# A change to a kernel

A Trainium2 kernel in raw Bass. Each change is traced through the code before it is run; then its result is given, and at the end why.

## The inputs

From the reference program:

~~~python
D_MODEL = 1024
BATCH = 1
SEQ = 128
DEPTH = 1
DEC_BATCH = 1
DEC_SEQ = 2048
PAST_LEN = 128
GRID_W = 64
D_MIX = D_MODEL
D_RNN = D_MIX // 2
D_HY = D_MIX - D_RNN
N_RNN_HEADS = 8
RNN_HEAD_DIM = D_RNN // N_RNN_HEADS
RG_CONV_W = 4
RG_C = 8.0
HY_CONV_W = 3
HY_ORDER = 2
HY_BANDS = 16
HY_EMB = 1 + 2 * HY_BANDS
HY_FH = 64
HY_DECAY_TARGET = 1e-2
HY_DECAY_PCT_SHORT = 0.3
HY_DECAY_PCT_LONG = 1.5
D_FF = ((8 * D_MODEL // 3 + 127) // 128) * 128
FFN_CONV_W = 3
D_IN = 2 * D_RNN + 3 * D_HY
N_MOD = 6
EPS = 1e-6
kernel_name = 'hymba_rglru_hyena_prefix_dit_step'
~~~

The reference program's inputs, by name, type and shape:

~~~text
x_prompt: float32 [1, 128, 1024]
x_sample: float32 [1, 2048, 1024]
state_rglru: float32 [1, 1, 2, 512]
c: float32 [1, 1024]
c_ctx: float32 [1024]
w_ada: float32 [1, 1024, 6144]
b_ada: float32 [1, 6144]
g_norm1: float32 [1, 1024]
g_norm2: float32 [1, 1024]
w_in: float32 [1, 1024, 2560]
rg_conv_w: float32 [1, 4, 512]
rg_conv_b: float32 [1, 512]
rg_gate_w: float32 [1, 2, 2, 8, 64, 64]
rg_gate_b: float32 [1, 2, 2, 512]
rg_a: float32 [1, 2, 512]
hy_conv_w: float32 [1, 3, 1536]
hy_conv_b: float32 [1, 1536]
hf_w1: float32 [1, 33, 64]
hf_b1: float32 [1, 64]
hf_w2: float32 [1, 64, 64]
hf_b2: float32 [1, 64]
hf_w3: float32 [1, 64, 2048]
hf_freq: float32 [1, 2, 64]
hy_bias: float32 [1, 2, 512]
g_rnn_out: float32 [1, 512]
g_hy_out: float32 [1, 512]
w_out: float32 [1, 1024, 1024]
w_up: float32 [1, 1024, 5632]
ffn_conv_w: float32 [1, 3, 3, 2816]
ffn_conv_b: float32 [1, 2816]
w_down: float32 [1, 2816, 1024]
g_final: float32 [1024]
~~~

## The kernel

This version passes the check below. Parts that the changes do not touch are left out, as marked.

~~~python
import math
from contextlib import ExitStack
import numpy as np
import concourse.bass as bass
from concourse import mybir
from concourse.alu_op_type import AluOpType as ALU
F32 = mybir.dt.float32
F32R = mybir.dt.float32r
ACT = mybir.ActivationFunctionType
P = 128
D_MODEL = 1024
KM = D_MODEL // P
SEQ_LAT, SEQ_CTX = 2048, 128
T = SEQ_LAT + SEQ_CTX
# ... lines 15 to 22 left out
HY_FH = 64
# ... lines 24 to 30 left out
NB = len(TOKEN_BLOCKS)
CTX_AT = SEQ_LAT
TT = T // P
POS_LAT, POS_CTX = 2 * SEQ_LAT, 2 * SEQ_CTX
POS = POS_LAT + POS_CTX
POS_HALF = POS // 2
# ... lines 37 to 46 left out
LAT, CTX = 0, 1
# ... lines 48 to 54 left out
PAD_AT_LAT, PAD_AT_CTX = 2, 2 + SEQ_LAT + 3
# ... lines 56 to 59 left out
    def __init__(self, engine, sem, start=0):
        self.engine, self.sem, self.start, self.n = engine, sem, start, 0
    def done(self, instruction):
        self.n += 1
        instruction.then_inc(self.sem, 1)
    def wait(self):
        self.engine.wait_ge(self.sem, self.start + self.n)
# ... lines 67 to 72 stand in the diff
        "whole": sb(tag + "_w_whole", [P, KM, P], F32),
        "hi": sb(tag + "_w_hi", [P, 2, KM, P], F32R),
        "lo": sb(tag + "_w_lo", [P, 2, KM, P], F32R),
        "loaded": sem(f"{tag}_w_loaded"),
# ... lines 77 to 80 left out
def weight_split(nc, pool, wb, n, u, first=False, free=None):
# ... lines 82 to 87 left out
                            ALU.subtract).then_inc(wb["ready"], 1)
ADA_CHUNKS, MLP_SLOTS = ADA_EARLY // 512, 4
HOME_AFTER = 4 * CT + 2
LAST_PARTS = [(2, [(0, 1000, 0)]), (4, [(1000, 1880, 1000)]),
# ... lines 92 to 97 stand in the diff
    return t[:, :SEQ_LAT].rearrange("p (a h b) -> p h a b", h=2, b=32)[:, h]
def in_proj(nc, sem, d, keep):
    with ExitStack() as ctx:
        def sb(name, shape, dt=F32):
            return ctx.enter_context(nc.sbuf_tensor(name, shape, dt))
        def psum(name, shape, dt=F32):
            return ctx.enter_context(nc.psum_tensor(name, shape, dt))
        xh_first, xl_first = (sb(q + "_first", [P, DIRECT, KM, P], F32R) for q in ("xh", "xl"))
        padded = sb("padded", [P, PAD_LEN])
        result = sb("in_result", [P, T])
        shared, x = keep["home"][:, :3 * T], keep["home"][:, 3 * T:]
# ... lines 109 to 117 left out
        with ExitStack() as lent:
            def borrowed(name, shape):
                return lent.enter_context(nc.sbuf_tensor(name, shape, F32))
            wada = borrowed("wada", [P, ADA_CHUNKS, KM, 512])
            ada_rows = borrowed("ada_rows_early", [P, 2, 512])[:, 0]
            feats, hidden = borrowed("feats", [P, POS_HALF]), borrowed("hidden", [P, POS_HALF])
            angle, turns = borrowed("angle", [P, MLP_SLOTS, 512]), borrowed("turns", [P, MLP_SLOTS, 512])
# ... lines 125 to 148 left out
        forward_h, decay, backward_h = (shared[:, j * T:(j + 1) * T] for j in range(3))
# ... lines 150 to 174 left out
        home_loaded = sem("hy_home_loaded")
# ... lines 176 to 194 left out
        with nc.Block() as block:
            @block.sync
            def _(sp):
# ... lines 198 to 217 left out
                for half in range(2):
                    at = half * HY_FH
                    to, of = slice(at, at + HY_FH), slice(half * POS_HALF, half * POS_HALF + POS_HALF)
                    sp.dma_start(w1[at:at + HY_EMB, to], d["mlp_w1"]).then_inc(mlp_loaded, 16)
                    sp.dma_start(w2[to, to], d["mlp_w2"]).then_inc(mlp_loaded, 16)
                    sp.dma_start(feats[at:at + HY_EMB], d["feats"][:, of]).then_inc(feats_loaded, 16)
# ... lines 224 to 239 left out
                for half in range(2):
                    sp.dma_start(d["hidden"][:, half * POS_HALF:half * POS_HALF + POS_HALF],
                                 hidden[half * HY_FH:half * HY_FH + HY_FH]).then_inc(hidden_stored, 16)
                for t in range(12, TT):
                    load_row(t)
                for n in range(N_IN):
# ... lines 246 to 257 left out
                    if n == HOME_AFTER:
                        sp.wait_ge(filled, FILLED["hyena"])
                        sp.dma_start(keep["decay"][:], d["decay"][0]).then_inc(home_loaded, 16)
                        sp.dma_start(keep["w3"][:], d["mlp_w3"][0]).then_inc(home_loaded, 16)
# ... lines 262 to 270 stand in the diff
                        sp.dma_start(x[:], d["pre"][pre_slot("y", ct)]).then_inc(y_loaded, 16)
                sp.wait_ge(state_done, 2 * CT)
                sp.dma_start(d["states"], states[:]).then_inc(states_stored, 16)
                sp.wait_ge(part_ready, len(LAST_PARTS) - 1)
# ... lines 275 to 282 left out
                sp.wait_ge(home_loaded, 16 * 7)
            @block.scalar
            def _(act):
                def evict(n):
# ... lines 287 to 301 left out
                    for b, (s, w) in enumerate(TOKEN_BLOCKS):
                        act.wait_ge(wb["block_done"], n * NB + b + 1)
                        for at, width, m in segments(s, w):
                            to = at + (PAD_AT_LAT if m == LAT else PAD_AT_CTX - CTX_AT)
# ... lines 306 to 308 left out
                def gates(ct, direction):
# ... lines 310 to 315 left out
                    for gate in range(2):
                        at = gb0 + (2 * direction + gate) * CT + ct
                        for b, (s, w) in enumerate(TOKEN_BLOCKS):
                            n = gate_number(ct, direction, gate, b)
                            act.wait_ge(gate_mm, n + 1)
                            if gate == 0:
                                to = root[:, s:s + w]
                            elif direction == 0:
                                to = gated_x[:, s:s + w]
                            else:
                                to = gate_i[:, b % 2, :w]
# ... lines 327 to 334 left out
                    nc.scalar.activation(decay, root, ACT.Exp, scale=keep["nsp8"][:, at:at + 1]).then_inc(decay_done, 1)
# ... lines 336 to 378 left out
                def evict_first(i):
                    u, b = FIRST_UNITS[i]
                    s, w = TOKEN_BLOCKS[b]
                    bank = banks[:, i % NB]
                    act.wait_ge(wb["block_done"], i + 1)
                    if u:
                        nc.scalar.activation(result[:, s:s + w], bank[:, :w], ACT.Copy).then_inc(bank_free, 1)
                        return
                    for at, width, m in segments(s, w):
                        to = at + (PAD_AT_LAT if m == LAT else PAD_AT_CTX - CTX_AT)
# ... lines 389 to 443 left out
            def _(dve):
                own = Steps(dve, tap_done)
                def convolve_last(n):
                    kind, tile = UNITS[n]
                    dve.wait_ge(result_stored, 16 * stores_before(n))
                    for part, (evicted, spans) in enumerate(LAST_PARTS):
                        dve.wait_ge(bank_free, n * NB + evicted)
                        for tap in range(1, 4):
# ... lines 452 to 462 left out
                            if tap < 3:
                                own.done(last)
                                own.wait()
# ... lines 466 to 469 left out
                def convolve(n):
                    kind, tile = UNITS[n]
                    channel, first_tap, y = (tile, 0, x) if kind == "x" else (CT + tile, 1, result)
                    dve.wait_ge(bank_free, n * NB + NB if n else FIRST_UNITS.index((0, NB - 1)) + 1)
# ... lines 474 to 478 left out
                    for tap in range(first_tap, 4):
# ... lines 480 to 493 left out
                        if tap < 3:
                            own.done(last)
                            own.wait()
# ... lines 497 to 526 left out
                def softplus():
                    own = Steps(dve, dve_step)
# ... lines 529 to 534 left out
                    own.wait()
                    own.done(nc.vector.reciprocal(work[:, 3, :], work[:, 2, :]))
                    own.wait()
                    own.done(nc.vector.tensor_tensor(work[:, 2, :], work[:, 1, :], work[:, 3, :], ALU.mult))
                    own.wait()
                    own.done(nc.vector.tensor_tensor(work[:, 3, :], work[:, 2, :], work[:, 2, :], ALU.mult))
                    own.done(nc.vector.memset(work[:, 4, :], 1.0 / 19))
                    own.wait()
                    for odd in range(17, 0, -2):
                        own.done(nc.vector.tensor_tensor(work[:, 4, :], work[:, 4, :], work[:, 3, :], ALU.mult))
                        own.wait()
                        own.done(nc.vector.tensor_scalar(work[:, 4, :], work[:, 4, :], 1.0 / odd, None, ALU.add))
                        own.wait()
# ... lines 548 to 550 left out
                    own.wait()
                    own.done(nc.vector.tensor_tensor(work[:, 5, :], work[:, 5, :], work[:, 4, :], ALU.add))
                    own.wait()
                    own.done(nc.vector.tensor_scalar(keep["sp4"][:], work[:, 5, :], RG_C / 2, None, ALU.mult))
                    own.done(nc.vector.tensor_scalar(keep["nsp8"][:], work[:, 5, :], -RG_C, None, ALU.mult))
                    own.wait()
# ... lines 557 to 665 left out
            def _(pool):
# ... lines 667 to 676 left out
                for cleared in (w1, w2, feats):
# ... lines 678 to 684 left out
                for n, (layer, b) in enumerate(flat):
# ... lines 686 to 689 left out
                        weight_split(nc, pool, wb, n // 7, n // 7, first=True)
                for n in range(2, N_IN):
                    weight_split(nc, pool, wb, n, n % 2, free=FIRST_UNITS.index((0, NB - 1)) + 1 if n == 2 else None)
                    if n - 2 in gates_of:
# ... lines 694 to 702 stand in the diff
            def _(pe):
                def chunk(c):
                    pe.wait_ge(wada_loaded[c], 16)
                    if c:
                        pe.wait_ge(chunk_copied, c)
                    for k in range(KM):
                        group = k % 4
                        q = slice(COND_COLS * group, COND_COLS * group + COND_COLS)
                        last = pe.matmul(ada_sums[q], act_c[:, k], wada[:, c, k], start=(k < 4), stop=(k >= 4))
                    last.then_inc(chunk_done, 1)
                def mlp(n):
                    layer, b = flat[n]
                    s, w = POS_BLOCKS[b]
                    if layer == 1:
                        pe.wait_ge(sine_done, flat.index((0, b)) + 1)
                    if n >= 4:
                        pe.wait_ge(scaled, n - 3)
                    pe.matmul(banks[:, n % 4, :w], (w2 if layer else w1)[:], feats[:, s:s + w],
# ... lines 721 to 811 left out
def interleave(*lists):
    keyed = [((i + 0.5) / len(x), n, i) for n, x in enumerate(lists) for i in range(len(x))]
    return [lists[n][i] for _, n, i in sorted(keyed)]
def moved(stages, *names):
    out = []
    for stage, j in stages:
        out.append((stage, j))
        if stage in names:
            out.append((stage + "_send", j))
            if j >= 2:
                out.append((stage + "_fetch", j - 2))
            if j == 7:
                out += [(stage + "_fetch", 6), (stage + "_fetch", 7)]
    return out
def one_ahead(producer, consumer):
    return [(producer, 0)] + [x for j in range(8) for x in ((producer, j + 1), (consumer, j)) if x[1] < 8]
def numbered(stage, *which):
    return [(stage, j) for j in which]
CONV_FIRST = (numbered("turn_rows", 0, 1) + numbered("first", 0, 1) + numbered("turn_rows", 2) + numbered("first", 2, 3)
              + numbered("turn_rows", 3) + numbered("first", 4, 5, 6, 7))
CONV_MIDDLE = (numbered("second", 0, 1, 2, 3) + [x for j in range(4) for x in (("back1", j), ("second", j + 4))]
               + numbered("back1", 4, 5, 6, 7))
CONV_LAST = (numbered("turn_pairs", 0, 1, 2, 3) + numbered("back2", 0) + numbered("turn_pairs", 4, 5) + numbered("back2", 1)
             + numbered("turn_pairs", 6, 7) + numbered("back2", 2, 3))
FILTER_FIRST, FILTER_SECOND = one_ahead("taps", "f_first"), numbered("f_second", *range(8))
CONV_CHAIN = CONV_FIRST + CONV_MIDDLE + CONV_LAST
FILTER_CHAIN = FILTER_FIRST + FILTER_SECOND
BATCHES = {"turn_rows": 4, "first": 8, "second": 8, "back1": 8, "turn_pairs": 8, "back2": 4, "taps": 8, "f_first": 8, "f_second": 8,
           "ctx_turn": 1, "ctx_forward": 1, "ctx_back": 1, "ctx_taps": 1, "ctx_filter": 1,
           "ada": LATE_PER_TURN, "ada_turn": LATE_PER_TURN}
def ada(j):
    return [("ada", j), ("ada_turn", j)]
MOVED = ("first", "f_first")
# ... lines 845 to 847 left out
SEND_FIRST_AND_TAPS = moved([("bulk_first", 0)] + CONV_FIRST[:2] + FILTER_FIRST[:1] + CONV_FIRST[2:5] + FILTER_FIRST[1:2]
                            + CONV_FIRST[5:], *MOVED)
FILTER_ONCE = moved(interleave(FILTER_FIRST, [("ctx_taps", 0)]) + [("load_second", 0)], *MOVED)
WITH_FILTER = (CONV_MIDDLE[:2] + FILTER_FIRST[IN_GAP:IN_GAP + 1] + CONV_MIDDLE[2:3] + FILTER_FIRST[IN_GAP + 1:]
               + CONV_MIDDLE[3:4] + interleave(CONV_MIDDLE[4:], ada(1) + ada(2)))
LAST_HALF = ([("bulk_last", 0)] + interleave(CONV_LAST, FILTER_SECOND[:6], ada(3) + [("ctx_back", 0)])
             + interleave(FILTER_SECOND[6:], [("ctx_filter", 0)]))
def from_taps(n):
    return moved(interleave(FILTER_FIRST[n:IN_GAP], CTX_FORWARD + ada(0)) + WITH_FILTER + LAST_HALF, *MOVED)
FIRST_TURN, BOTH = from_taps(0), SEND_FIRST_AND_TAPS + from_taps(TAPS_IN_FIRST)
ONLY_CONV = moved([("ctx_turn", 0), ("ctx_forward", 0)] + ada(0) + ada(1) + [("load_w_out", 0)] + CONV_MIDDLE + ada(2)
                  + interleave(CONV_LAST, ada(3) + [("ctx_back", 0)]), *MOVED)
# ... lines 860 to 865 stand in the diff
def hyena(nc, sem, d, keep, finished):
    with ExitStack() as ctx:
        def sb(name, shape, dt=F32):
            return ctx.enter_context(nc.sbuf_tensor(name, shape, dt))
        hidden, decay, w3, f_first_t = (keep[q] for q in ("hidden", "decay", "w3", "f_first_t"))
# ... lines 871 to 873 left out
        v = sb("hy_v", [P, T])
        z = sb("hy_z", [P, T])
        gates = sb("hy_gates", [P, T])
        rows = sb("hy_rows", [P, 16, P])
        sent = sb("hy_sent", [P, 4, 4, P])
        spectrum = sb("hy_spectrum", [P, 32, P])
        spectrum_c = sb("hy_by_channel", [P, 64, 64])
        swapped = rows[:, 8:].rearrange("p (j q) c -> p j q c", q=4)
        gated = swapped.rearrange("p j q c -> p j (q c)")
        taps = spectrum_c[:, 0:16].rearrange("p (j q h) b -> p j q (h b)", j=2, q=4)
        f_sent = sb("f_sent", [P, 4, 4, P])
        f_spectrum = sb("f_spectrum", [P, 32, P])
        f_re, f_im = sb("filter_re", [P, 32, P]), sb("filter_im", [P, 32, P])
        ctx_rows, ctx_y, ctx_tmp = sb("ctx_rows", [P, P]), sb("ctx_y", [P, 2, P]), sb("ctx_tmp", [P, 2, P])
        ctx_taps, ctx_f = sb("ctx_taps", [P, 2, P]), sb("ctx_f", [P, 3, P])
        wada, ada_rows = sb("wada_late", [P, 2, KM, P]), sb("ada_rows", [P, P])
        conv_bank = ctx.enter_context(nc.psum_tensor("conv_bank", [P, 4, 512], F32))
        filter_bank = ctx.enter_context(nc.psum_tensor("filter_bank", [P, 3, 512], F32))
# ... lines 892 to 894 left out
        mm = {q: sem(f"{q}_mm") for q in BATCHES}
        out = {q: sem(f"{q}_out") for q in BATCHES}
        sent_done = [sem(f"hy_sent{i}_done") for i in range(4)]
        f_sent_done = [sem(f"f_sent{i}_done") for i in range(4)]
# ... lines 899 to 911 left out
        def each_turn(engine, batch, both=True):
# ... lines 913 to 924 left out
        with nc.Block() as block:
            @block.sync
            def _(sp):
                def load_filter_inputs(ct):
                    sp.dma_start(decay[:], d["decay"][ct]).then_inc(decay_loaded, 16)
# ... lines 930 to 939 left out
                def batch(stage, j, ct, order, turn, f_turn):
                    if stage == "first_fetch":
                        sp.wait_ge(sent_done[j % 4], sends_before("first", j, turn, f_turn) * 16 + 16)
                        sp.dma_start(spectrum[SLOT_ROWS[j]:P:8], across(d["swap_first"][j])).then_inc(spectrum_loaded, 16)
                    elif stage == "f_first_fetch":
                        sp.wait_ge(f_sent_done[j % 4], sends_before("f_first", j, turn, f_turn) * 16 + 16)
                        sp.dma_start(f_spectrum[SLOT_ROWS[j]:P:8],
                                     across(d["swap_f_first"][j])).then_inc(f_spectrum_loaded, 16)
# ... lines 948 to 960 left out
                    elif stage == "load_w_out":
                        sp.wait_ge(out["taps"], 2 * CT * 8)
# ... lines 963 to 965 left out
                    elif stage == "bulk_last" and ct + 1 < CT:
                        if order == 1:
                            load_v(ct + 1)
                        else:
                            sp.wait_ge(out["taps"], ct * 16 + 16)
# ... lines 971 to 981 left out
            def _(pe):
                def batch(stage, j, ct, order, turn, f_turn):
                    if (stage, j) in CONV_CHAIN:
                        at = CONV_CHAIN.index((stage, j))
                        bank = conv_bank[:, at % 4, :]
# ... lines 987 to 991 left out
                    elif (stage, j) in FILTER_CHAIN:
                        at = FILTER_CHAIN.index((stage, j))
                        bank = filter_bank[:, at % 3]
                        before, jb = FILTER_CHAIN[at - 3 if at >= 3 else 21 + at]
                        if at >= 3:
                            pe.wait_ge(out[before], f_turn * 8 + (jb + 1))
                            if before == "f_second":
                                pe.wait_ge(re_ready, f_turn * 9 + (jb + 2))
                        elif turn is not None:
                            pe.wait_ge(out[before], f_turn * 8 + (jb - 7))
                            if before == "f_second":
                                pe.wait_ge(re_ready, f_turn * 9 + (jb - 7))
                    four = lambda t: t.rearrange("p (q c) -> p q c", q=4)
# ... lines 1005 to 1024 left out
                    elif stage == "back1":
# ... lines 1026 to 1028 left out
                        for q in range(4):
                            g = 4 * j + q
                            last = pe.matmul(four(bank)[:, q], spectrum[:, g], back1_t[:, g], start=True, stop=True)
                    elif stage == "turn_pairs":
                        if j == 0:
                            pe.wait_ge(out["back1"], turn * 8 + 8)
                        flat = spectrum_c[:].rearrange("p r b -> p (r b)")
                        for q in range(4):
                            g = 4 * j + q
                            last = pe.transpose(four(bank)[:, q], flat[:, g:4096:32], ident[:])
                    elif stage == "back2":
                        pe.wait_ge(out["turn_pairs"], turn * 8 + 2 * j + 2)
                        for q in range(8):
                            last = pe.matmul(bank[:, 64 * q:64 * q + 64], spectrum[:, 8 * j + q], back2_t[:],
                                             start=True, stop=True)
                    elif stage == "taps":
                        if j == 0 and f_ct(order, turn, ct):
# ... lines 1046 to 1057 stand in the diff
                        if turn is None and j == 0:
                            pe.wait_ge(second_loaded, 16)
                        for q in range(4):
                            last = pe.matmul(four(bank)[:, q], second_t[:, 4 * j + q], f_spectrum[:, 4 * j + q],
                                             start=True, stop=True)
                    elif stage == "ctx_turn":
# ... lines 1064 to 1068 left out
                        last = pe.transpose(ctx_bank[:, 0, :P], (v, z)[order][:, CTX_AT:T], ident[:])
                    elif stage == "ctx_forward":
                        pe.wait_ge(out["ctx_turn"], turn + 1)
                        pe.wait_ge(out["ctx_taps"], taps_done(turn))
                        for part in range(2):
                            last = pe.matmul(ctx_bank[:, 0, P * part:P * part + P], ctx_fwd[:, 0, part], ctx_rows[:],
# ... lines 1075 to 1089 left out
                    elif stage == "ctx_filter":
                        pe.wait_ge(out["ctx_taps"], f_turn + 1)
# ... lines 1092 to 1099 left out
                    elif stage == "ada":
# ... lines 1101 to 1105 left out
                        for k in range(KM):
                            group = k % 4
                            q = slice(COND_COLS * group, COND_COLS * group + COND_COLS)
# ... lines 1109 to 1115 left out
                    last.then_inc(mm[stage], 1)
                each_turn(pe, batch)
            @block.scalar
            def _(act):
                def batch(stage, j, ct, order, turn, f_turn):
                    at = CONV_CHAIN.index((stage, j)) if (stage, j) in CONV_CHAIN else 0
                    bank = conv_bank[:, at % 4, :]
# ... lines 1123 to 1132 stand in the diff
                            act.wait_ge(out["back2"], turn * 4 + 4)
                        nc.scalar.activation(rows[:, 4 * j:4 * j + 4].rearrange("p q c -> p (q c)"), bank,
                                             ACT.Copy).then_inc(out[stage], 1)
                    elif stage == "first":
                        act.wait_ge(mm[stage], turn * 8 + j + 1)
                        if sends_before(stage, j, turn, f_turn):
                            act.wait_ge(sent_done[j % 4], sends_before(stage, j, turn, f_turn) * 16)
                        nc.scalar.activation(sent[:, j % 4].rearrange("p q c -> p (q c)"), bank,
                                             ACT.Copy).then_inc(out[stage], 1)
                    elif stage == "f_first":
                        act.wait_ge(mm[stage], f_turn * 8 + j + 1)
                        if sends_before(stage, j, turn, f_turn):
                            act.wait_ge(f_sent_done[j % 4], sends_before(stage, j, turn, f_turn) * 16)
                        nc.scalar.activation(f_sent[:, j % 4].rearrange("p q c -> p (q c)"), filtered,
                                             ACT.Copy).then_inc(out[stage], 1)
                    elif stage == "second":
                        act.wait_ge(mm[stage], turn * 8 + j + 1)
# ... lines 1150 to 1153 left out
                        to = swapped[:, j % 2].rearrange("p q c -> p (q c)")
                        nc.scalar.activation(to[0:64], bank[64:128], ACT.Copy)
                        nc.scalar.activation(to[64:128], bank[0:64], ACT.Copy).then_inc(swap_ready, 1)
                    elif stage == "back1":
                        act.wait_ge(mm[stage], turn * 8 + j + 1)
                        nc.scalar.activation(spectrum_c[:, 8 * j:8 * j + 8, :].rearrange("p r b -> p (r b)"), bank,
                                             ACT.Copy).then_inc(out[stage], 1)
                    elif stage == "f_second":
                        act.wait_ge(mm[stage], f_turn * 8 + j + 1)
                        to = f_re[:, 4 * j:4 * j + 4].rearrange("p q c -> p (q c)")
                        nc.scalar.activation(to[0:64], filtered[0:64], ACT.Copy)
                        last = nc.scalar.activation(to[64:128], filtered[0:64], ACT.Copy).then_inc(re_ready, 1)
                        if j == 0:
                            act.wait_ge(re_ready, f_turn * 9 + 1)
                            nc.scalar.activation(f_re[96:97, 0], filtered[96:97, 0:P], ACT.Copy).then_inc(re_ready, 1)
                    elif stage == "turn_pairs":
                        act.wait_ge(mm[stage], turn * 8 + j + 1)
                        nc.scalar.activation(spectrum[:, 4 * j:4 * j + 4].rearrange("p q c -> p (q c)"), bank,
                                             ACT.Copy).then_inc(out[stage], 1)
                    elif stage == "ctx_turn":
                        act.wait_ge(mm[stage], turn + 1)
                        nc.scalar.activation(ctx_rows[:], ctx_bank[:, 0, :P], ACT.Copy).then_inc(out[stage], 1)
                    elif stage == "ctx_filter":
                        act.wait_ge(mm[stage], f_turn + 1)
# ... lines 1178 to 1180 left out
                        act.wait_ge(ctx_copied, f_turn * 2 + 1)
                        nc.scalar.activation(ctx_f[0:1, 2], ctx_f[0:1, 1], ACT.Copy).then_inc(ctx_copied, 1)
                        act.wait_ge(ctx_copied, f_turn * 2 + 2)
                        nc.scalar.activation(ctx_f[0:1, 1], ctx_f[0:1, 1], ACT.Copy, scale=0.0).then_inc(out[stage], 1)
                    elif stage == "ada":
                        act.wait_ge(mm[stage], turn * LATE_PER_TURN + j + 1)
                        if j:
                            act.wait_ge(mm["ada_turn"], turn * LATE_PER_TURN + j)
# ... lines 1189 to 1194 left out
            def _(pool):
# ... lines 1196 to 1198 left out
                def batch(stage, j, ct, order, turn, f_turn):
                    if stage == "second":
                        if j == 0:
                            pool.wait_ge(out["f_second"], turn * 8 + 8)
# ... lines 1203 to 1216 left out
            def _(dve):
                def batch(stage, j, ct, order, turn, f_turn):
                    at = CONV_CHAIN.index((stage, j)) if (stage, j) in CONV_CHAIN else 0
                    bank = conv_bank[:, at % 4, :]
                    filtered = filter_bank[:, FILTER_CHAIN.index((stage, j)) % 3] if (stage, j) in FILTER_CHAIN else None
                    bias = params[:, bass.ds(ct + (hb0 + order * CT), 1)]
                    flat4 = lambda t: t.rearrange("p q c -> p (q c)")
                    if stage == "second":
# ... lines 1225 to 1227 left out
                        nc.vector.tensor_tensor(flat4(spectrum[:, 4 * j:4 * j + 4]), bank, flat4(f_re[:, 4 * j:4 * j + 4]),
# ... lines 1229 to 1233 left out
                    elif stage == "back2":
                        dve.wait_ge(mm[stage], turn * 4 + j + 1)
                        if j >= 2:
                            dve.wait_ge(out[stage], turn * 4 + j + 3)
                        nc.vector.scalar_tensor_tensor(
                            out=gated[:, j % 2].rearrange("p (m b) -> p m b", b=8),
                            in0=(v, z)[order][:, :SEQ_LAT].rearrange("p (m b) -> p m b", b=32)[:, :, 8 * j:8 * j + 8], scalar=bias,
                            in1=bank.rearrange("p (b m) -> p m b", b=8), op0=ALU.mult, op1=ALU.add).then_inc(biased, 1)
                    elif stage == "taps":
                        if j == 0 and f_ct(order, turn, ct):
                            dve.wait_ge(decay_loaded, f_ct(order, turn, ct) * 16)
                        dve.wait_ge(mm[stage], f_turn * 8 + j + 1)
                        if j >= 2:
                            dve.wait_ge(mm["f_first"], f_turn * 8 + j - 1)
                        nc.vector.tensor_tensor(flat4(taps[:, j % 2]), filtered, flat4(decay[:, 4 * j:4 * j + 4]),
                                                ALU.mult).then_inc(out[stage], 1)
                    elif stage == "f_second":
                        if j == 0:
                            dve.wait_ge(re_ready, f_turn * 9 + 2)
                        dve.wait_ge(mm[stage], f_turn * 8 + j + 1)
                        to = flat4(f_im[:, 4 * j:4 * j + 4])
                        nc.vector.tensor_copy(to[64:128], filtered[64:128])
                        last = nc.vector.tensor_scalar(to[0:64], filtered[64:128], -1.0, None, ALU.mult)
                        if j == 0:
                            last.then_inc(im_step, 1)
                            dve.wait_ge(im_step, f_turn * 2 + 1)
                            nc.vector.memset(f_im[32:33, 0], 0.0)
                            nc.vector.memset(f_im[96:97, 0], 0.0).then_inc(im_step, 1)
                            dve.wait_ge(im_step, f_turn * 2 + 2)
# ... lines 1263 to 1265 left out
                    elif stage == "ctx_taps":
                        dve.wait_ge(mm[stage], f_turn + 1)
                        nc.vector.tensor_tensor(flat4(ctx_taps[:]), ctx_bank[:, 1, 0:2 * P], flat4(decay[:, 32:34]),
                                                ALU.mult).then_inc(out[stage], 1)
                    elif stage == "ctx_forward":
                        dve.wait_ge(mm[stage], turn + 1)
                        u_re, u_im = ctx_bank[:, 0, 0:P], ctx_bank[:, 0, P:2 * P]
                        for part, (p, q, op) in enumerate(((0, 1, ALU.subtract), (1, 2, ALU.add))):
                            done = turn * 4 + 2 * part
                            nc.vector.tensor_tensor(ctx_y[:, part], u_re, ctx_f[:, p], ALU.mult)
                            nc.vector.tensor_tensor(ctx_tmp[:, part], u_im, ctx_f[:, q], ALU.mult).then_inc(ctx_step, 1)
# ... lines 1277 to 1281 left out
                    elif stage == "ctx_back":
                        dve.wait_ge(mm[stage], turn + 1)
# ... lines 1284 to 1291 left out
                    elif stage == "ada_turn":
                        dve.wait_ge(mm[stage], turn * LATE_PER_TURN + j + 1)
# ... lines 1294 to 1316 left out
        last = pe.matmul(bank[:, n * P:n * P + P], column(n).broadcast_to([P, P]), ident[:], start=True, stop=True)
# ... lines 1318 to 1323 left out
def down_memory(nc):
    with ExitStack() as ctx:
        def sb(name, shape, dt=F32):
            return ctx.enter_context(nc.sbuf_tensor(name, shape, dt))
# ... lines 1328 to 1340 left out
    first = {KF - 1: DOWN_GROUPS[g][0]} if len(DOWN_GROUPS[g]) == 3 else {}
    if g == 0:
        return {kind: first if kind == "evict" else {} for kind in kinds}
    before = DOWN_GROUPS[g - 1]
    if len(DOWN_GROUPS[g]) == 3:
        at = ((0, 1), (3, 4, 5), (3, 4, 5), (3, 4, 5), (3, 4, 5), (6, 8, 10), (11, 13, 15))
    elif len(before) == 3:
        at = ((0, 3), (8, 12, 16), (9, 13, 17), (10, 14, 18), (11, 15, 19), (14, 18, 21), (19,))
    else:
        at = ((1,), (3,), (4,), (5,), (6,), (9,), ())
# ... lines 1351 to 1354 left out
def ffn_down(nc, sem, d, keep, memory, up):
# ... lines 1356 to 1375 left out
    def bank(i, half):
        return banks[:, 2 * (3 - i % 4) + half]
    def tokens(g):
        first, count = DOWN_ORDER[DOWN_GROUPS[g][0]], len(DOWN_GROUPS[g])
# ... lines 1380 to 1395 left out
    def load_h(sp, n):
# ... lines 1397 to 1399 left out
        for to, at, w in tokens(g):
            sp.dma_start(h[:, n % 3, to:to + w], d["hidden_ff"][k][:, at:at + w]).then_inc(h_loaded[n % 3], 16)
# ... lines 1402 to 1450 left out
        for half in range(2):
# ... lines 1452 to 1528 left out
        for half in range(2):
# ... lines 1530 to 1546 left out
    def vector(dve):
# ... lines 1548 to 1552 left out
        def evict(i):
# ... lines 1554 to 1558 left out
            for half in range(2):
# ... lines 1560 to 1564 left out
                nc.vector.tensor_tensor(gated[:], bank(i, half), gate[:, cols], ALU.mult).then_inc(gate_done, 1)
# ... lines 1566 to 1602 left out
        for half in range(2):
# ... lines 1604 to 1608 left out
def out_and_up(nc, sem, d, keep, finished, down_sem):
    pitch = GRID_W + 2
    memory = down_memory(nc)
    with ExitStack() as ctx:
        def sb(name, shape, dt=F32):
            return ctx.enter_context(nc.sbuf_tensor(name, shape, dt))
        row = D_MODEL
# ... lines 1616 to 1623 left out
        banks = ctx.enter_context(nc.psum_tensor("out_up_banks", [P, 8, 512], F32))
        wb = weight_buffers(sb, sem, keep["zero"], "up")
        with ExitStack() as lent:
            def borrowed(name, shape, dt=F32):
                return lent.enter_context(nc.sbuf_tensor(name, shape, dt))
# ... lines 1629 to 1643 left out
        acc, turned_banks, sums = banks[:, 0:5], banks[:, 5:7], banks[:, 7, 0:2]
# ... lines 1645 to 1666 left out
        taps = [(dy, dx) for dy in range(3) for dx in range(3)]
# ... lines 1668 to 1673 left out
        def o_count(t, part=-1):
# ... lines 1675 to 1695 left out
        with nc.Block() as block:
            @block.sync
            def _(sp):
# ... lines 1699 to 1733 left out
                first, second = o_parts(0)
# ... lines 1735 to 1777 left out
            def _(act):
# ... lines 1779 to 1781 left out
                def high_o(t, part):
                    if t >= 2:
                        act.wait_ge(acc_done, 4 * (t - 1))
                    nc.scalar.activation(oh[:, t % 2, part], o[:, t % 2, part], ACT.Copy).then_inc(o_hi, 1)
# ... lines 1786 to 1817 left out
                def lower(t):
# ... lines 1819 to 1838 left out
                def tile(f, early=None):
                    for b in range(NB):
                        act.wait_ge(wb["block_done"], block_count(f, GATE, b))
                        start = UP_BLOCKS[b][0] * P
                        for at, width, m in block_parts(b):
                            bank = factor_bank[:, 1] if isinstance(f, int) and f == b == 0 else gate_bank[:, b % 2]
# ... lines 1845 to 1856 left out
                first, second = o_parts(0)
# ... lines 1858 to 2029 left out
            def _(dve):
# ... lines 2031 to 2064 left out
                def upper(t):
# ... lines 2066 to 2108 left out
                def tile(f):
                    own = Steps(dve, tap_done, f * (len(taps) - 1))
                    dve.wait_ge(gate_out, f * NB + (2 + NB))
                    dve.wait_ge(h_stored, f * 16 + 16)
                    for n, (dy, dx) in enumerate(taps):
# ... lines 2114 to 2130 left out
                        if n < len(taps) - 1:
                            own.done(last)
                            own.wait()
# ... lines 2134 to 2149 left out
    return j, p // 32, p // 8 % 4
def slot_b(j, q, i):
    return 16 * (2 * (j % 2) + q) + 4 * (j // 2) + i
def unit_root(x, n):
# ... lines 2154 to 2167 stand in the diff
        w = unit_root(b * k, 4096)[:, None] * unit_root(np.outer(b, b), 64)
        second[k, 0, :, 0], second[k, 1, :, 0], second[k, 0, :, 1], second[k, 1, :, 1] = w.real, -w.imag, w.imag, w.real
        w = w.T
        back1[k, 0, :, 0], back1[k, 1, :, 0], back1[k, 1, :, 1], back1[k, 0, :, 1] = w.real, w.imag, w.real, -w.imag
    w = unit_root(32 * b, 4096)[:, None] * unit_root(np.outer(b, np.arange(32)), 64)
    second[0, 1, :, 0, :32], second[0, 1, :, 1, :32] = w.real, w.imag
    back1[0, 0, :32, 1], back1[0, 1, :32, 1] = 2 * w.real.T, 2 * w.imag.T
    second[0, 0, :, 0, 32], second[0, 0, :, 1, 32] = 1, (-1.0) ** b
    back1[0, 0, 32, 0], back1[0, 1, 32, 0] = 1, (-1.0) ** b
    w = unit_root(np.outer(b, np.arange(1, 32)), 64)
# ... lines 2178 to 2184 stand in the diff
        re = 2 * np.cos(2 * np.pi * a * k / 64) if k else np.ones(32)
        im = -2 * np.sin(2 * np.pi * a * k / 64) if k else (-1.0) ** a
        for half in range(2):
            back2[k, 0, half, half], back2[k, 1, half, half] = re / 4096, im / 4096
    return (first.reshape(P, P), filter_first.reshape(P, P), second.reshape(32, P, P).transpose(1, 0, 2),
            back1.reshape(32, P, P).transpose(1, 0, 2), back2.reshape(P, 64))
def context_tables():
    n, k = np.arange(256), np.arange(128)
    w = unit_root(np.outer(n, k), 256)
    re, im = w.real.copy(), w.imag.copy()
    im[:, 0] = (-1.0) ** n
    forward = np.stack([re, im], 1).reshape(2, P, 2, P)
    back_re, back_im = 2 * w.real.T[:, :P] / 256, 2 * w.imag.T[:, :P] / 256
# ... lines 2198 to 2200 left out
def filter_tables():
    f32 = np.float32
    deltas = np.abs(np.linspace(math.log(1e-2) / 1.5, math.log(1e-2) / 0.3, D_HY, dtype=f32))
    bands = np.linspace(1e-4, HY_BANDS - 1, HY_BANDS, dtype=f32)
# ... lines 2205 to 2219 stand in the diff
    return feats, decay
def build(nc, d):
    with ExitStack() as ctx:
        def stage_semaphores():
# ... lines 2224 to 2228 left out
        keep = {name: ctx.enter_context(nc.sbuf_tensor(name, shape, F32)) for name, shape in (
# ... lines 2230 to 2233 left out
        keep["filled"], keep["z_stored"] = (ctx.enter_context(nc.semaphore(name)) for name in ("filled", "hy_z_stored"))
        home_life = ExitStack()
        for name, shape in (("home", [P, 2 * POS]), ("w3", [P, 2, P]), ("f_first_t", [P, P])):
            keep[name] = home_life.enter_context(nc.sbuf_tensor(name, shape, F32))
        keep["hidden"], keep["decay"] = keep["home"][:, :POS], by_position(keep["home"][:, POS:])
# ... lines 2239 to 2260 left out
def layout(x_prompt, x_sample, state_rglru, c, c_ctx, w_ada, b_ada, g_norm1, g_norm2, w_in, rg_conv_w, rg_conv_b,
# ... lines 2262 to 2277 left out
    first, filter_first, second, back1, back2 = latent_tables()
    ctx_forward, ctx_back = context_tables()
    feats, decay = filter_tables()
# ... lines 2281 to 2317 left out
~~~

## The check

Each version is built for the chip and then run in the instruction-level simulator with its race detector on. The run must end, and the outputs must be finite and agree with the reference within bounds. A version can fail by a data race, a semaphore race, a deadlock, NaN or inf, wrong values, a read of memory that it has not written, or a refusal by the build. The simulator fills memory that was never written with NaN and refuses most reads of bytes that still belong to an earlier tile.

## Change 1, to the kernel above

~~~diff
--- before.py
+++ after.py
@@ -67,6 +67,8 @@
 def segments(start, width):
     cut = min(max(CTX_AT, start), start + width)
     return [(s, w, m) for s, w, m in ((start, cut - start, LAT), (cut, start + width - cut, CTX)) if w]
+ROW_TILES_LAT = POS_LAT // P
+HALVES = (slice(0, P // 2), slice(P // 2, P))
 def weight_buffers(sb, sem, zero, tag):
     return {
         "zero": zero[:].unsqueeze(2).broadcast_to([P, KM, P]),
@@ -92,6 +94,8 @@
               (5, [(1880, SEQ_LAT, 1880), (CTX_AT, T, PAD_AT_CTX - PAD_AT_LAT)])]
 def by_position(t):
     return t.rearrange("p (t n) -> p t n", n=P)
+def by_half(t):
+    return t[:, :POS_LAT].rearrange("p (x t n) -> p x t n", x=2, t=2)
 def of_half(t, h, apart):
     if apart:
         return t[:, h * SEQ_LAT // 2:(h + 1) * SEQ_LAT // 2].rearrange("p (a b) -> p a b", b=32)
@@ -262,9 +266,12 @@
                         sp.dma_start(keep["f_first_t"][:], d["filter_first_table"]).then_inc(home_loaded, 16)
                         for way in range(2):
                             half = slice(way * HY_FH, way * HY_FH + HY_FH)
-                            to, of = by_position(keep["hidden"][half]), by_position(d["hidden"])
-                            sp.dma_start(to[:, 0:32, half], of[:, 0:32, half]).then_inc(home_loaded, 16)
-                            sp.dma_start(to[:, 32 + way], of[:, 32 + way]).then_inc(home_loaded, 16)
+                            to, of = keep["hidden"][half], d["hidden"]
+                            latent = of[:, way * POS_LAT // 2:way * POS_LAT // 2 + POS_LAT // 2]
+                            sp.dma_start(by_half(to)[:, :, way], latent.rearrange("p (x n) -> p x n", x=2))\
+                              .then_inc(home_loaded, 16)
+                            own = slice(POS_LAT + way * P, POS_LAT + way * P + P)
+                            sp.dma_start(to[:, own], of[:, own]).then_inc(home_loaded, 16)
                     if n % 4 == 0 and 0 <= ct < CT:
                         sp.wait_ge(input_ready, 2 * ct + 2)
                         sp.wait_ge(result_stored, 16 * (stores_before(4 * ct + 1) + 1))
@@ -694,9 +701,10 @@
                         gate_x(*gates_of[n - 2])
                 pool.wait_ge(mixed_stored, 16 * CT)
                 pool.wait_ge(hidden_stored, 32)
-                upper, lower = by_position(keep["hidden"][HY_FH:]), by_position(keep["hidden"][:HY_FH])
+                upper, lower = keep["hidden"][HY_FH:], keep["hidden"][:HY_FH]
                 pool.wait_ge(wb["ready"], N_IN)
-                for n, part in enumerate((upper[:, :33, :HY_FH], upper[:, 32, HY_FH:], lower[:, :32, HY_FH:], lower[:, 33])):
+                for n, part in enumerate((by_half(upper)[:, :, 0], upper[:, POS_LAT:POS_LAT + P], by_half(lower)[:, :, 1],
+                                          lower[:, POS_LAT + P:])):
                     nc.gpsimd.memset(part, 0.0).then_inc(filled, 1)
                     pool.wait_ge(filled, FILLED["act_c"] + n + 1)
             @block.tensor
@@ -860,6 +868,8 @@
 SLOT_ROWS = [j % 2 * 4 + j // 2 for j in range(8)]
 def across(rows):
     return rows.rearrange("(k s) i c -> (s i) k c", s=4)
+def by_part(rows):
+    return rows.rearrange("(k s) i c -> s k (i c)", s=4)
 def eighths(t, j, apart):
     order = "p (h a b) -> p h a b" if apart else "p (a h b) -> p h a b"
     return t[:, :SEQ_LAT].rearrange(order, h=2, b=32)[:, :, :, 8 * j:8 * j + 8]
@@ -1046,12 +1056,15 @@
                             pe.wait_ge(w3_loaded, f_ct(order, turn, ct) * 16)
                         for q in range(4):
                             rt = 4 * j + q
-                            last = pe.matmul(four(bank)[:, q], hidden[:, rt * P:rt * P + P],
+                            last = pe.matmul(four(bank)[:, q], hidden[:, rt:POS_LAT:ROW_TILES_LAT],
                                              w3[:, f_order(order, turn)], start=True, stop=True)
                     elif stage == "f_first":
                         pe.wait_ge(out["taps"], f_turn * 8 + j + 1)
-                        last = pe.matmul(bank, f_first_t[:], taps[:, j % 2].rearrange("p q c -> p (q c)"),
-                                         start=True, stop=True)
+                        for crossed in range(2):
+                            for way in range(2):
+                                of, to = HALVES[way], HALVES[way ^ crossed]
+                                last = pe.matmul(four(bank)[to, crossed::2], f_first_t[of, to], taps[of, j % 2, crossed::2],
+                                                 start=True, stop=True)
                     elif stage == "f_second":
                         if j == 0:
                             pe.wait_ge(f_spectrum_loaded, f_turn * 128 + 128)
@@ -1123,10 +1136,10 @@
                     filtered = filter_bank[:, FILTER_CHAIN.index((stage, j)) % 3] if (stage, j) in FILTER_CHAIN else None
                     if stage == "first_send":
                         act.wait_ge(out["first"], turn * 8 + j + 1)
-                        nc.scalar.dma_start(d["swap_first"][j], sent[:, j % 4]).then_inc(sent_done[j % 4], 16)
+                        nc.scalar.dma_start(by_part(d["swap_first"][j]), sent[:, j % 4]).then_inc(sent_done[j % 4], 16)
                     elif stage == "f_first_send":
                         act.wait_ge(out["f_first"], f_turn * 8 + j + 1)
-                        nc.scalar.dma_start(d["swap_f_first"][j], f_sent[:, j % 4]).then_inc(f_sent_done[j % 4], 16)
+                        nc.scalar.dma_start(by_part(d["swap_f_first"][j]), f_sent[:, j % 4]).then_inc(f_sent_done[j % 4], 16)
                     elif stage == "turn_rows":
                         act.wait_ge(mm[stage], turn * 4 + j + 1)
                         if j == 2:
@@ -2154,14 +2167,14 @@
     return np.exp(-2j * np.pi * (x % n) / n)
 def latent_tables():
     b = np.arange(64)
-    first, filter_first = np.zeros((2, 32, 2, 32, 2, 2)), np.zeros((64, 2, 32, 2, 2))
+    first, filter_first = np.zeros((2, 32, 2, 2, 2, 32)), np.zeros((2, 64, 2, 2, 32))
     for k in range(32):
         re = unit_root(b * k, 64).real
         im = unit_root(b * k, 64).imag if k else unit_root(b * 32, 64).real
         for q in range(4):
-            first[q // 2, :, q % 2, k, 0, q % 2], first[q // 2, :, q % 2, k, 1, q % 2] = re[:32], im[:32]
-        for q in range(2):
-            filter_first[:, q, k, 0, q], filter_first[:, q, k, 1, q] = re, im
+            first[q // 2, :, q % 2, q % 2, 0, k], first[q // 2, :, q % 2, q % 2, 1, k] = re[:32], im[:32]
+        for way in range(4):
+            filter_first[way // 2, :, way % 2, 0, k], filter_first[way // 2, :, way % 2, 1, k] = re, im
     second = np.zeros((32, 2, 64, 2, 64))
     back1 = np.zeros((32, 2, 64, 2, 64))
     for k in range(1, 32):
@@ -2178,7 +2191,7 @@
     second[0, 0, :, 0, 33:], second[0, 0, :, 1, 33:] = w.real, w.imag
     back1[0, 0, 33:, 0], back1[0, 1, 33:, 0] = 2 * w.real.T, 2 * w.imag.T
     j, s, i = row_places(np.arange(P))
-    second = second[:, s // 2, slot_b(j, s % 2, i)]
+    second = second[:, s % 2, slot_b(j, s // 2, i)]
     back2 = np.zeros((32, 2, 2, 2, 32))
     a = np.arange(32)
     for k in range(32):
@@ -2205,15 +2218,18 @@
     feats, decay = np.zeros((HY_EMB, POS), f32), np.zeros((CT, P, ROW_TILES, P), f32)
     m = np.arange(P)
     for rt in range(ROW_TILES):
-        if rt < 32:
-            length, n = SEQ_LAT, 64 * (m // 2) + slot_b(rt // 4, m % 2, rt % 4)
+        places = np.arange(rt * P, rt * P + P)
+        if rt < ROW_TILES_LAT:
+            way, half, b = m // 64, m // 32 % 2, m % 32
+            length, n = SEQ_LAT, 64 * (32 * half + b) + slot_b(rt // 4, way ^ rt % 2, rt % 4)
+            places = ROW_TILES_LAT * (64 * half + 32 * way + b) + rt
         else:
             length, n = SEQ_CTX, 128 * (rt - 32) + m
         pos = np.where(n < length, n, 2 * length - n).astype(f32)
         t = pos / f32(length - 1)
         omega = f32(2.0 * math.pi) * pos / f32(length)
         angle = omega[:, None] * bands[None, :]
-        feats[:, rt * P:rt * P + P] = np.concatenate([t[:, None], np.cos(angle), np.sin(angle)], 1).T
+        feats[:, places] = np.concatenate([t[:, None], np.cos(angle), np.sin(angle)], 1).T
         row = np.exp(-t[:, None] * deltas[None, :])
         row[n == length] = 0.0
         decay[:, :, rt, :] = row.reshape(P, CT, P).transpose(1, 0, 2)
~~~

### Trace

1. The hunks in order.
- Constants `ROW_TILES_LAT` (4096 // 128 = 32) and `HALVES` are added.
- `by_half` is added, a view of the first 4096 columns as (2, 2, 1024).
- The SP loads of `keep["hidden"]` change; they add to `home_loaded`.
- The Pool zero fills of the same buffer change; they add to `filled`.
- `by_part` is added, a view of the DRAM `swap_*` rows.
- The `taps` matmul reads `hidden` with a step of 32. `f_first` becomes four matmuls into one filter bank.
- The two ACT sends go to permuted DRAM rows.
- The host tables `first`, `second`, `feats` and `decay` are reordered, and `filter_first` now has all four of its 64×64 blocks filled.

2. Hidden layout. The host puts a position at `ROW_TILES_LAT * (64 * half + 32 * way + b) + rt`, which is 2048·half + 1024·way + 32·b + rt. SP takes `latent` from 2048·h, h being the SP loop's `way`, and splits it into x (two runs of 1024). Its destination `by_half(to)[:, :, way]` has home column 2048·x + 1024·h + n, so x is the table's `way`, and n = 32·b + rt. Both sides are [64, 2, 1024].
PE reads `hidden[:, rt:POS_LAT:ROW_TILES_LAT]`. Column m is home column 32·m + rt, so m = 64·x + 32·h + b. For rt = 0 the last column is 4064; for rt = 17, 4081; for rt = 31, 4095. Each slice has 128 columns. The host uses `way, half, b = m // 64, m // 32 % 2, m % 32`, the same split.

3. Is every byte written? The lower 64 partitions receive t = 0 from SP and zeros at `by_half(lower)[:, :, 1]`. The upper ones receive t = 1 and zeros at t = 0. Context tile 32 is loaded below and zeroed above; tile 33 is the reverse. SP and Pool therefore cover all 4352 columns of both halves without overlap. Forward rows meet n < 2048 (half 0) and backward rows n >= 2048, as `w3` over 128 partitions needs. There are still four memsets and seven loads, so `sp.wait_ge(home_loaded, 16 * 7)` holds. The fills still follow `pool.wait_ge(hidden_stored, 32)`, and the loads follow `sp.wait_ge(filled, FILLED["hyena"])`. The value of `FILLED` is left out, but the increment count is unchanged.

4. Features and decay. `feats[:, places]` receives [33, 128] at 128 distinct columns. Latent places cover 0 to 4095 once; context places start at 4096. The MLP works column by column, so a permutation survives it. `decay[:, :, rt, :]` stays indexed by output partition m, which is the `taps` output partition. The zero at n == 2048 falls on half 1, b = 0 with slot 0. This closes.

5. `filter_first` has shape (2, 64, 2, 2, 32). Input row is 64·way + a, output row is 64·h + 32·part + k, and all four 64×64 blocks are equal. Tap column q of batch j holds n = 64·a + slot_b(j, way ^ q%2, q), with a = 32·half + b.
With crossed = 0, way 0 goes from rows 0:64 to 0:64 and way 1 from 64:128 to 64:128, columns 0 and 2. With crossed = 1, way 0 goes to 64:128 and way 1 to 0:64, columns 1 and 3. The output half is way ^ crossed, exactly the slot parity. Each call is K = 64, M = 64, N = 256. The four outputs tile [128, 4, 128] once each.

6. Row order after the swap. Output row is 32·s + k with s = 2·parity + part. `first` has the same output form: q%2, then part, then k. `by_part` sends SBUF partition 32·s + k to DRAM row 4·k + s. `across` then gives spectrum partition SLOT_ROWS[j] + 8·(4·s + i). `row_places` reads s = p // 32, and the new `second[:, s % 2, slot_b(j, s // 2, i)]` takes part = s%2 and parity = s//2. Numbers: parity 1, part 0, k = 5 is source row 69, s = 2, DRAM row 22, and `across` puts it at s = 2, k = 5. The filter path uses the same table. Values agree.

7. Is the send legal? Its source is [128, 4, 128] and its destination [4, 32, 512]: 65536 elements each, in the same order. SBUF partitions remain dim 0, so the partition rule for DMA access patterns is kept. Whether the builder demands equal shapes is not shown; the Trainium skill does not say. On the rule for how many engines a DMA uses, slowest dims of 128 and 4 allow at most four engines, which costs speed only. Completion still totals 16, so `sp.wait_ge(sent_done[j % 4], ... * 16 + 16)` still waits for the whole send.

8. Do the four f_first matmuls harm one another? Each has `start=True`, which the Trainium skill's PSUM page says clears written-bits over the bank and touched quadrants, but not data. Nothing accumulates across them, so no finished value is lost.
A second hazard remains. That page says that TensorE writes from different row tiles into one bank and quadrant can collide. The second matmul (rows 64:128 to 64:128) and the third (rows 0:64 to 64:128) use different row tiles and the same two quadrants of one filter bank, with no wait between. This is a real chip exposure. Their byte ranges are disjoint: columns 0 and 2 against 1 and 3. Both also sit in one queue, and the TensorE page says matmuls start and end in program order. A race detector working over bytes and engines has no conflict here; one that models row tiles would report B. The printed lines do not decide which model is used.

9. Handoffs around f_first. The increment is on the last matmul alone: `last.then_inc(mm[stage], 1)`. TensorE ends matmuls in program order, so ACT's wait for `f_turn * 8 + j + 1` covers all four. DVE reuses `taps[:, j % 2]` at j >= 2 after `mm["f_first"]` reaches j - 1 in the first turn: 1 at j = 2, 6 at j = 7. That is the preceding use of the slot. The filter-bank waits keep their counts. Operands start at partitions 0 or 64, legal tile positions, with `f_first_t[of, to]` and `taps[of]` on equal partitions.

10. The permutations agree from host table to spectrum, all new reads are written first, and semaphore counts stand. The riskiest access is `four(bank)[to, crossed::2]`, shared by different row tiles in one bank: it is ordered at queue level and byte-disjoint, but a row-tile collision check could refuse it. Second is the unequal-shape send. Neither is a certain failure of this check; a pass is forecast, with B the main alternative.

Verdict before the run: it passes the check (chance of passing: 58 in 100).

### Result

The version failed with a data race.

~~~text
PsumBankConflict: PSUM bank conflict (core 0): PE WRITE(filter_bank) and the earlier PE WRITE(filter_bank) both use PSUM bank 6, partitions 64-95, and nothing orders them: the earlier instruction is PE instruction #2684 and engine PE is only synchronized with PE instructions through #2678. PSUM collision: two Tensor Engine matmuls from different row tiles (stationary operands at SBUF partitions 64 and 0, tiling mode 64x64) write the same PSUM bank quadrant (partitions 64-127 and 64-127) without ordering. The PE array runs different row tiles of one tiling mode concurrently; on trn2 this is NRT error 1004 (PSUM_COLLISION) at 4 or more fp32 columns per matmul and silently wrong sums at 1-2 columns.
Prior Instruction I-5250 :  PE Matmult out=[dt.float32@filter_bank_set+99328:[[1536, 64], [256, 2], [1, 128]]] in=[dt.float32@hy_by_channel_set+262144:[[4096, 64], [256, 2], [1, 128]], dt.float32@f_first_t_set+8256:[[128, 64], [1, 64]]] start_tensor_calc=True stop_tensor_calc=True tile_size=(64, 64) tile_position=(64, 64) 
Current Instruction I-5251 :  PE Matmult out=[dt.float32@filter_bank_set+99456:[[1536, 64], [256, 2], [1, 128]]] in=[dt.float32@hy_by_channel_set+128:[[4096, 64], [256, 2], [1, 128]], dt.float32@f_first_t_set+64:[[128, 64], [1, 64]]] start_tensor_calc=True stop_tensor_calc=True tile_size=(64, 64) tile_position=(0, 64) 
~~~

## Trying a fix

Step 8 found this fault: I-5250 is its second matmul (SBUF partitions 64), I-5251 its third (partitions 0), both on `filter_bank` partitions 64-127. A completion wait between the `crossed` pairs is needed; it also separates the first and fourth, which share the lower half.

~~~diff
--- before.py
+++ after.py
@@ -907,4 +907,5 @@
         sent_done = [sem(f"hy_sent{i}_done") for i in range(4)]
         f_sent_done = [sem(f"f_sent{i}_done") for i in range(4)]
+        f_straight_done = sem("f_straight_done")
         spectrum_loaded, pairs_loaded, f_spectrum_loaded = (sem(q) for q in (
             "hy_spectrum_loaded", "hy_pairs_loaded", "f_spectrum_loaded"))
@@ -1062,4 +1063,7 @@
                         pe.wait_ge(out["taps"], f_turn * 8 + j + 1)
                         for crossed in range(2):
+                            if crossed:
+                                last.then_inc(f_straight_done, 1)
+                                pe.wait_ge(f_straight_done, f_turn * 8 + (j + 1))
                             for way in range(2):
                                 of, to = HALVES[way], HALVES[way ^ crossed]
~~~

Each batch increments `f_straight_done` once, on its second matmul, and the wait for `f_turn * 8 + (j + 1)` holds the crossed pair until both straight matmuls have completed. Within each pair the output quadrants differ. The wait needs only PE's earlier work, so it adds no deadlock. Risks are one more semaphore, whose allocation is in left-out lines, and a fault in the permuted sends or table values that the early stop hid; the trace's arithmetic makes the latter unlikely. Chance of passing: 79 in 100.

The patched version passed the check.

The run confirms that one completion wait between the pairs removes the collision, and that with the kept sends and reordered tables the outputs agree with the reference; it was not run on a chip. This is a cure by the measured bank and quadrant rule. It gives up the overlap of straight and crossed matmuls, while the two of a pair may still overlap. Giving the crossed pair a bank of its own would need another plan of the banks: `conv_bank` and `filter_bank` already take seven of the eight, and `ctx_bank` needs PSUM too.

## Why change 1 failed

The deciding rule is on the Trainium skill's PSUM page: two TensorE writes from different row tiles of one tiling mode must be ordered by software when they meet in one bank and quadrant, whichever columns they write. Before the change, one 128-row matmul wrote each `f_first` bank.

A chip would be harmed by the failing version: each matmul has 256 columns, past the four at which that page gives error 1004. The AWS guide quoted there forbids different row tiles in one bank altogether, which leaves the two matmuls inside each pair unsettled.

The trace in hindsight. Step 8 named the pair and the rule, then set against them "Both also sit in one queue" and "Their byte ranges are disjoint". Neither answers a rule that goes by bank and quadrant. The check's text does not name PSUM bank conflicts, so "The printed lines do not decide which model is used" was fair in itself; but with no wait in the printed loop, a data race was the better forecast.

Step 8 also missed the first and fourth matmuls, which share the lower half. Step 10 repeated "ordered at queue level" and, though it called this the riskiest access, still forecast a pass.

Step 7's doubt about the unequal shapes of the sends did not come true: the patched version keeps those lines, builds and passes.

To carry over. When one matmul is split into row tiles, list each piece's stationary start partition, tiling mode, output bank and quadrants; two pieces from different row tiles of one tiling mode in the same bank and quadrant need a wait or an explicit drain between them, since neither queue order nor disjoint columns protects them.
